# A change to a kernel

A Trainium2 kernel in raw Bass. Each change is traced through the code before it is run; then its result is given, and at the end why.

## The inputs

From the reference program:

~~~python
D_MODEL = 1024
BATCH = 1
SEQ = 1024
DEPTH = 1
BRANCH_WIDTH = D_MODEL // 2
N_BRANCHES = 3
GM_CHUNK = 128
GM_GROUPS = 8
GM_GROUP_DIM = BRANCH_WIDTH // GM_GROUPS
DN_HEADS = 4
DN_HEAD_DIM = BRANCH_WIDTH // DN_HEADS
DN_CHUNK = 64
CONV_WIDTH = 4
SB_HEADS = 8
SB_HEAD_DIM = BRANCH_WIDTH // SB_HEADS
SB_BLOCK = 128
D_FF = 4 * D_MODEL
NORM_EPS = 1e-6
PROJ_SIZES = (BRANCH_WIDTH, BRANCH_WIDTH, BRANCH_WIDTH, BRANCH_WIDTH, BRANCH_WIDTH, BRANCH_WIDTH, DN_HEADS, DN_HEADS, BRANCH_WIDTH, BRANCH_WIDTH, BRANCH_WIDTH, N_BRANCHES * D_MODEL)
P_IN = 9 * BRANCH_WIDTH + 2 * DN_HEADS + N_BRANCHES * D_MODEL
kernel_name = "hybrid_gated_gmlp_deltanet_stickbreaking"
_drawn_inputs = setup_inputs
def setup_inputs(seed: int = 0) -> dict:
    key = jax.random.key(seed)
    ks = jax.random.split(key, 16)
    f32 = jnp.float32
    nrm = lambda k, shp: jax.random.normal(k, shp, f32)
    x = nrm(ks[0], (BATCH, SEQ, D_MODEL))
    norm_g = 1.0 + 0.05 * nrm(ks[1], (DEPTH, 4, D_MODEL))
    w_in = nrm(ks[2], (DEPTH, D_MODEL, P_IN)) * D_MODEL ** -0.5
    b_in = 0.01 * nrm(ks[3], (DEPTH, P_IN))
    sgu_ln_g = 1.0 + 0.05 * nrm(ks[4], (DEPTH, BRANCH_WIDTH))
    sgu_ln_b = 0.01 * nrm(ks[5], (DEPTH, BRANCH_WIDTH))
    w_spatial = nrm(ks[6], (DEPTH, GM_GROUPS, GM_CHUNK, GM_CHUNK)) * GM_CHUNK ** -0.5
    b_spatial = 1.0 + 0.05 * nrm(ks[7], (DEPTH, GM_GROUPS, GM_CHUNK))
    conv_w = nrm(ks[8], (DEPTH, CONV_WIDTH, 3 * BRANCH_WIDTH)) * CONV_WIDTH ** -0.5
    a_log = jnp.log(jax.random.uniform(ks[9], (DEPTH, DN_HEADS), f32, 1.0, 16.0))
    dt = jnp.exp(jax.random.uniform(ks[10], (DEPTH, DN_HEADS), f32, float(np.log(1e-3)), float(np.log(1e-1))))
    dt_bias = dt + jnp.log(-jnp.expm1(-dt))
    dn_norm_g = 1.0 + 0.05 * nrm(ks[11], (DEPTH, DN_HEAD_DIM))
    w_branch = nrm(ks[12], (DEPTH, N_BRANCHES, BRANCH_WIDTH, D_MODEL)) * BRANCH_WIDTH ** -0.5
    w_out = nrm(ks[13], (DEPTH, D_MODEL, D_MODEL)) * D_MODEL ** -0.5
    w_ff1 = nrm(ks[14], (DEPTH, D_MODEL, D_FF)) * D_MODEL ** -0.5
    w_ff2 = nrm(ks[15], (DEPTH, D_FF, D_MODEL)) * D_FF ** -0.5
    return {"x": x, "norm_g": norm_g, "w_in": w_in, "b_in": b_in,
            "sgu_ln_g": sgu_ln_g, "sgu_ln_b": sgu_ln_b, "w_spatial": w_spatial, "b_spatial": b_spatial,
            "conv_w": conv_w, "a_log": a_log, "dt_bias": dt_bias, "dn_norm_g": dn_norm_g,
            "w_branch": w_branch, "w_out": w_out, "w_ff1": w_ff1, "w_ff2": w_ff2}
def setup_inputs(seed=0):
    import zlib
    import numpy as np
    out = dict(_drawn_inputs(seed))
    spreads = {}
    factors = {'b_in': 4.605, 'sgu_ln_g': 4.056, 'sgu_ln_b': 8.0, 'b_spatial': 2.834, 'dn_norm_g': 2.815}
    for name, (base, spread) in spreads.items():
        noise = np.random.default_rng([zlib.crc32(name.encode()), seed]).standard_normal(out[name].shape)
        drawn = base * np.exp(spread * noise) if base else spread * noise
        out[name] = jnp.asarray(drawn.astype(out[name].dtype))
    for name, factor in factors.items():
        out[name] = (out[name] * factor).astype(out[name].dtype)
    return out
~~~

## The kernel

This version passes the check below. Parts that the changes do not touch are left out, as marked.

~~~python
import concourse.bass as bass
from concourse import mybir
from contextlib import ExitStack
import numpy as np
P = 128
D = 1024
S = 1024
KT = D // P
HALF = 512
BW = 512
EPS = 1e-6
NCH = S // P
N_SB = 6
# ... lines 14 to 19 left out
N_PAIRS = 72
# ... lines 21 to 30 left out
N_CONST = C_LEV + N_LEV
V_NORM = 0
V_BIN = V_NORM + 32
V_LNG = V_BIN + 60
# ... lines 35 to 40 left out
V_BSP = V_BBD + 8
N_COLS = V_BSP + 4 * P
def hybrid_decoder_layer(nc, xT, w_stream, w_bd, w_spT, cols_in, consts_in, outT):
    f32, f32r, bf16 = mybir.dt.float32, mybir.dt.float32r, mybir.dt.bfloat16
    ACT, ALU = mybir.ActivationFunctionType, mybir.AluOpType
    ds = bass.ds
# ... lines 47 to 51 left out
    def sb(name, shape, dt=f32):
        return scope[0].enter_context(nc.sbuf_tensor(name, shape, dt))
    def sem(name):
        return top.enter_context(nc.semaphore(name))
    with top:
        consts = sb("consts", [P, N_CONST, P])
        cols = sb("cols", [P, N_COLS])
        ident = consts[:, C_ID, :]
        ones = sb("ones", [P, P])
        eps_tile = sb("eps", [P, 1])
        eps = eps_tile[:]
        up_incl, up_strict, lo_incl = consts[:, C_UPI, :], consts[:, C_UPS, :], consts[:, C_LOI, :]
        w_raw = [sb(f"w_raw{s}", [P, KT * P]) for s in range(2)]
        w_hi = [sb(f"w_hi{s}", [P, KT, P], f32r) for s in range(2)]
        w_lo = [sb(f"w_lo{s}", [P, KT, P], f32r) for s in range(2)]
        act_hi = sb("act_hi", [P, KT, S], f32r)
        act_lo = sb("act_lo", [P, KT, S], f32r)
        bd_g = sb("bd_g", [P, 4, NCH])
        bd_beta = sb("bd_beta", [P, 4, NCH])
        bd_gc = sb("bd_gc", [P, 4, NCH])
        bd_egc = sb("bd_egc", [P, 4, NCH])
        early = ExitStack()
# ... lines 74 to 85 stand in the diff
            bd = sb("bd", [P, NCH, 8])
            bt = [sb(f"bt{s}", [P, 4, NCH]) for s in range(5)]
        scope[0] = ExitStack()
# ... lines 89 to 127 left out
        with scope[0]:
            g_w = sb("g_w", [P, 8, P])
            g_v = sb("g_v", [P, 4, S])
# ... lines 131 to 140 stand in the diff
            y_hi = sb("y_hi", [P, 8, S], f32r)
            y_lo = sb("y_lo", [P, 8, S], f32r)
            m_acc = sb("m_acc", [P, 2, S])
# ... lines 144 to 148 left out
        with outer:
            scope[0] = outer
            mixed = sb("mixed", [P, KT, S])
            sum_sq = sb("sum_sq", [P, S])
            scope[0] = ExitStack()
            with scope[0]:
                n_sq = [sb(f"n_sq{s}", [P, S]) for s in range(3)]
                n_rstd = sb("n_rstd", [P, S])
                n_h = [sb(f"n_h{s}", [P, S]) for s in range(4)]
# ... lines 158 to 167 left out
        g_bank = [bank("gemm0"), bank("gemm1")]
        z_bank = [bank("z0"), bank("z1")]
        c_bank = bank("cumsum")
        o_bank = bank("attn_out")
        d_bank = [bank("dn0"), bank("dn1")]
        cum_bank = [c_bank, d_bank[0]]
        s_bank = [z_bank[0], z_bank[1], d_bank[1]]
        ones_set, cols_loaded = sem("ones_set"), sem("cols_loaded")
        loaded = sem("loaded")
        raw_loaded = [sem(f"raw_loaded{s}") for s in range(2)]
        hi_ready = [sem(f"hi_ready{s}") for s in range(2)]
        lo_ready = [sem(f"lo_ready{s}") for s in range(2)]
        blk_done = [sem(f"blk_done{s}") for s in range(2)]
        half_ready = sem("half_ready")
# ... lines 182 to 194 stand in the diff
        w_sq, w_added = sem("w_sq"), sem("w_added")
        dn_loaded, dn_conv, dn_silu, dn_sq = sem("dn_loaded"), sem("dn_conv"), sem("dn_silu"), sem("dn_sq")
        dn_chain = sem("dn_chain")
# ... lines 198 to 219 left out
        x1_ready = [sem(f"x1_ready{q}") for q in ("_even", "_odd")]
# ... lines 221 to 224 left out
        def tile_of(t, k):
            return t[:, ds(k, 1), :].rearrange("p k s -> p (k s)")
        def settle(eng):
            eng.sem_inc(apart, 1)
        def end_phase(eng, k):
            eng.drain().then_inc(phase, 1)
            eng.wait_ge(phase, 5 * k)
        def leave_phase(pe):
            pe.drain().then_inc(phase, 1)
# ... lines 234 to 249 stand in the diff
            t = slice(HALF * hf, HALF * hf + HALF)
            nc.tensor.matmul(g_bank[hf][:], w_hi[s][:, k, :], a_hi[:, k, t], start=(k == 0), stop=False)
            nc.tensor.matmul(g_bank[hf][:], w_hi[s][:, k, :], a_lo[:, k, t], start=False, stop=False)
            last = nc.tensor.matmul(g_bank[hf][:], w_lo[s][:, k, :], a_hi[:, k, t], start=False, stop=(k == KT - 1))
            if k == KT - 1:
                last.then_inc(half_ready if hf == 0 else blk_done[s], 1)
        def product_half(pe, n, s, hf, a_hi, a_lo, fills, ready=None):
            pe.wait_ge(bank_read[hf], 1 + fills)
            for k in range(KT):
                if ready is not None and hf == 0:
                    pe.wait_ge(*ready(k))
                product_step(pe, n, s, hf, k, a_hi, a_lo)
        def wait_half(eng, n, s, hf, halves):
            if hf == 0:
# ... lines 264 to 279 stand in the diff
        def sp_block(sp, n, s):
            load_weights(sp, n + 1, s)
            store_projection(sp, n, s)
        def act_block(act, n, s, func):
            take_projection(act, n, s, 0, func)
            take_projection(act, n, s, 1, func)
            split_hi(act, n + 1, s)
        def pe_block(pe, n, s, a_hi, a_lo, extra):
            for hf in range(2):
                product_half(pe, n, s, hf, a_hi, a_lo, 2 * n + s + extra)
# ... lines 290 to 293 left out
        def split_y_hi(act, p):
            act.wait_ge(y_ld[p // 2], 16)
            nc.scalar.activation(y_upper(p), y_lower(p).bitcast(f32), ACT.Copy).then_inc(yh_ready, 1)
        def split_y_lo(dve, p):
            dve.wait_ge(yh_ready, p + 1)
            nc.vector.tensor_tensor(y_lower(p), y_lower(p).bitcast(f32), y_upper(p).bitcast(f32), ALU.subtract).then_inc(yl_ready, 1)
# ... lines 300 to 324 left out
        def pe_beside(pe, b):
            for step in b.steps():
                blk, r = divmod(step, 16)
                hf, k = divmod(r, 8)
                n, s = b.n0 + blk // 2, blk % 2
                if k == 0:
                    pe.wait_ge(bank_read[hf], 1 + 2 * n + s)
                product_step(pe, n, s, hf, k, act_hi, act_lo)
        def act_beside(act, b):
            for step in b.steps():
                blk, r = divmod(step, 16)
                n, s = b.n0 + blk // 2, blk % 2
                if r == 7:
                    take_projection(act, n, s, 0, b.funcs[blk // 2])
                if r == 15:
                    take_projection(act, n, s, 1, b.funcs[blk // 2])
                    if b.funcs[blk // 2] == ACT.Gelu and s == 1:
                        exp_ln_tables()
                    split_hi(act, n + 1, s)
# ... lines 344 to 387 stand in the diff
                nc.scalar.activation(out[:, HALF * hf:HALF * hf + HALF], d_bank[hf][:], ACT.Ln, scale=scale, bias=eps).then_inc(ln_ready, 1)
            act.wait_ge(ln_ready, 2 * i + 2)
            nc.scalar.activation(out[:], out[:], ACT.Exp, scale=-0.5).then_inc(rstd_ready, 1)
# ... lines 391 to 416 left out
        def add_residual(ve, k):
            ve.wait_ge(n_chain, k + 1)
            ve.wait_ge(x_ld[k // 2], 16)
            ve.tensor_tensor(mixed[:, k, :], mixed[:, k, :], x_fin[:, k, :], ALU.add).then_inc(x1_ready[k % 2], 1)
        def add_output(ve, k):
            ve.wait_ge(n_chain, KT + k + 1)
            ve.wait_ge(x_ld[k // 2], 32)
            ve.tensor_tensor(x_fin[:, k, :], x_fin[:, k, :], mixed[:, k, :], ALU.add).then_inc(out_ready[k % 2], 1)
# ... lines 425 to 441 stand in the diff
                sp.wait_ge(stored[s], 1 + 16 * N_SB)
            end_phase(sp, 1)
            with sp.Fori(0, 4) as i:
# ... lines 445 to 452 left out
            for s in range(2):
                sp.wait_ge(stored[s], 1 + 16 * PAIR_DN)
# ... lines 455 to 474 left out
            for s in range(2):
                sp.wait_ge(stored[s], 1 + 16 * PAIR_SG)
# ... lines 477 to 493 left out
            for s in range(2):
                sp.wait_ge(stored[s], 1 + 16 * PAIR_BR)
            end_phase(sp, 4)
            for i in range(2):
                for q in range(6):
                    n, s = PAIR_BR + 3 * i + q // 2, q % 2
                    load_weights(sp, n + 1, s)
                    for r in range(4):
# ... lines 502 to 504 left out
                        if (i, q) != (0, 0) or r >= 2:
                            sp.wait_ge(bank_read[r % 2], 1 + 2 * PAIR_BR + 12 * i + 2 * q + r // 2)
                            load_gate(sp, i, q, r)
            end_phase(sp, 5)
            for r in range(4):
                sp.dma_start(x_fin[:, 2 * r:2 * r + 2, :], xT[2 * r:2 * r + 2].rearrange("k p s -> p k s")).then_inc(x_ld[r], 16)
# ... lines 511 to 513 left out
            for k in range(KT):
                sp.wait_ge(x1_ready[k % 2], k // 2 + 1)
                sp.dma_start(x1T[k], mixed[:, k, :]).then_inc(x1_st, 16)
            sp.wait_ge(x1_st, 16 * KT)
            end_phase(sp, 6)
            with sp.Fori(PAIR_FF, N_PAIRS - 1) as n:
                for s in range(2):
                    load_weights(sp, n + 1, s)
# ... lines 522 to 524 left out
            for k in range(KT):
                sp.wait_ge(out_ready[k % 2], k // 2 + 1)
                sp.dma_start(outT[k], x_fin[:, k, :]).then_inc(out_st, 16)
            sp.wait_ge(out_st, 16 * KT)
# ... lines 529 to 546 stand in the diff
            nc.scalar.activation(bd_beta[:], bd[:, :, 0:4].rearrange("p n h -> p h n"), ACT.Sigmoid).then_inc(small, 1)
            act.wait_ge(small, 6)
            nc.scalar.activation(bt[2][:], bt[1][:], ACT.Exp).then_inc(small, 1)
            act.wait_ge(small, 7)
            nc.scalar.activation(bt[2][:], bt[2][:], ACT.Ln, bias=1.0).then_inc(small, 1)
            for h in range(4):
                last = nc.scalar.activation(bt[3][:, h, :], cols[:, V_ALOG + h:V_ALOG + h + 1].broadcast_to([P, NCH]), ACT.Exp)
            last.then_inc(small, 1)
            act_block(act, N_SB - 1, 0, ACT.Identity)
            act.wait_ge(small, 12)
            nc.scalar.activation(bt[4][:], bd_gc[:], ACT.Exp).then_inc(small, 1)
# ... lines 558 to 563 left out
            with act.Fori(0, 4) as i:
                b = Beside(PAIR_AT + 2 * i, AT_SLOTS, (ACT.Identity,) * 2)
                act_beside(act, b)
                for hf in range(2):
                    act.wait_ge(at_vt, 2 * i + hf + 1)
                    nc.scalar.activation(a_v[:, 4 * hf:4 * hf + 4, :], z_bank[hf][:].rearrange("p (n c) -> p n c", c=P),
                                         ACT.Copy).then_inc(at_v, 1)
                def copy_z(y):
# ... lines 572 to 574 left out
                    nc.scalar.activation(a_z[y % 4][:, cols_of(y)], s_bank[y % 3][:, cols_of(y)], ACT.Copy, scale=0.125).then_inc(z_read, 1)
                def exp_z(y):
                    e = a_e[y % 3][:, cols_of(y)]
                    act.wait_ge(na_ready, NST * i + y + 1)
                    nc.scalar.activation(e, e, ACT.Exp).then_inc(e_ready, 1)
# ... lines 580 to 691 left out
            for b in range(4):
                for hf in range(2):
# ... lines 694 to 696 left out
                    nc.scalar.activation(g_vt[:, 4 * hf:4 * hf + 4, :], z_bank[hf][:].rearrange("p (n c) -> p n c", c=P), ACT.Copy).then_inc(g_act, 1)
# ... lines 698 to 703 left out
            for i in range(2):
                for q in range(6):
# ... lines 706 to 714 left out
                    if q % 3 == 2:
                        for dd in range(2):
# ... lines 717 to 719 left out
                            nc.scalar.activation(tile_of(act_hi, d), m_acc[:, dd, :], ACT.Copy).then_inc(mh_ready, 1)
            end_phase(act, 5)
            exp_ln_tables()
            with act.Fori(0, 4) as i:
                for s in range(2):
                    n = PAIR_OUT + i
                    for hf in range(2):
                        wait_half(act, n, s, hf, 2 * n + s + HALF_BRANCH)
                        settle(act)
                        nc.scalar.activation(tile_of(mixed, 2 * i + s)[:, HALF * hf:HALF * hf + HALF], g_bank[hf][:], ACT.Copy).then_inc(bank_read[hf], 1)
                    split_hi(act, n + 1, s)
                    act.wait_ge(w_added, 2 * i + s + 1)
                    for hf in range(2):
# ... lines 733 to 743 stand in the diff
                act.wait_ge(f_sqr, count)
                settle(act)
                nc.scalar.activation(tile_of(f_hi, blk)[:, HALF * hf:HALF * hf + HALF], f_t[hf][:], ACT.Copy).then_inc(f_hr, 1)
            def ff_group(g, last=False):
                with act.Fori(0, 4) as i:
                    for s in range(2):
                        n = PAIR_FF + 8 * g + i
                        for hf in range(2):
# ... lines 752 to 754 left out
                            nc.scalar.activation(f_t[hf][:], g_bank[hf][:], ACT.Relu).then_inc(bank_read[hf], 1)
                            ff_hi(2 * i + s, hf, c + 1)
                        split_hi(act, n + 1, s)
                def sum_squares(i, s):
                    for hf in range(2):
                        act.wait_ge(bank_read[hf], 1 + 2 * (PAIR_FF + 8 * g + 4 + i) + s + 1 + MIX_BRANCH)
                        act.wait_ge(w_added, 10 + 4 * i + 2 * s + hf)
                        settle(act)
                        nc.scalar.activation(f_sq[hf][:], tile_of(mixed, 2 * i + s)[:, HALF * hf:HALF * hf + HALF], ACT.Square).then_inc(w_sq, 1)
                with act.Fori(0, 3 if last else 4) as i:
                    for s in range(2):
                        split_hi(act, PAIR_FF + 8 * g + 4 + i + 1, s)
# ... lines 767 to 769 left out
                    for s in range(2):
                        sum_squares(3, s)
            with act.Fori(0, 3) as g:
# ... lines 773 to 788 stand in the diff
            for hf in range(2):
                t = slice(HALF * hf, HALF * hf + HALF)
                for k in range(KT):
                    nc.tensor.matmul(z_bank[hf][:], wbd_parts[:, k, :], act_hi[:, k, t], start=(k == 0), stop=False)
                    last = nc.tensor.matmul(z_bank[hf][:], wbd_parts[:, k, :], act_lo[:, k, t], start=False, stop=(k == KT - 1))
                last.then_inc(bd_mm, 1)
            for s in range(2):
                pe_block(pe, N_SB - 2, s, act_hi, act_lo, 0)
            pe.wait_ge(bdT_ready, 2)
# ... lines 798 to 804 left out
            nc.tensor.matmul(z_bank[1][:, 0:32], up_incl, bd_g[:].rearrange("p h n -> p (h n)"), start=True, stop=True).then_inc(bd_mm, 1)
# ... lines 806 to 980 left out
            for i in range(2):
                for q in range(6):
                    n, s = PAIR_BR + 3 * i + q // 2, q % 2
                    pe.wait_ge(lo_ready[s], n + 1)
                    for r in range(4):
                        dd, hf = divmod(r, 2)
                        t = slice(HALF * hf, HALF * hf + HALF)
                        pe.wait_ge(bank_read[hf], 1 + 2 * PAIR_BR + 12 * i + 2 * q + dd)
                        for k in range(4):
# ... lines 990 to 992 left out
                            nc.tensor.matmul(g_bank[hf][:], w_hi[s][:, kk, :], y_upper(y)[:, t], start=(k == 0), stop=False)
                            nc.tensor.matmul(g_bank[hf][:], w_hi[s][:, kk, :], y_lower(y)[:, t], start=False, stop=False)
                            last = nc.tensor.matmul(g_bank[hf][:], w_lo[s][:, kk, :], y_upper(y)[:, t], start=False, stop=(k == 3))
                        last.then_inc(half_ready if r < 3 else blk_done[s], 1)
            leave_phase(pe)
            with pe.Fori(0, 4) as i:
                for s in range(2):
                    n = PAIR_OUT + i
# ... lines 1001 to 1008 stand in the diff
                    for s in range(2):
# ... lines 1010 to 1016 stand in the diff
                        for hf in range(2):
                            product_half(pe, n, s, hf, f_hi, f_lo, 2 * n + s + MIX_BRANCH,
                                         ready=(lambda k: (f_lr, 1 + 16 * g + 2 * k + 2)) if s == 0 else None)
# ... lines 1020 to 1044 stand in the diff
            dve.wait_ge(small, 4)
            nc.vector.tensor_tensor(bt[0][:], bd[:, :, 4:8].rearrange("p n h -> p h n"),
                                    cols[:, V_DTB:V_DTB + 4, None].broadcast_to([P, 4, NCH]), ALU.add).then_inc(small, 1)
            dve.wait_ge(small, 5)
            nc.vector.scalar_tensor_tensor(bt[1][:], bt[0][:], -1.0, bt[0][:], ALU.mult, ALU.min).then_inc(small, 1)
            dve.wait_ge(small, 9)
# ... lines 1051 to 1062 stand in the diff
                def minus_abs(y):
                    t, z = cols_of(y), a_z[y % 4]
                    dve.wait_ge(z_read, NST * i + y + 1)
                    nc.vector.scalar_tensor_tensor(a_e[y % 3][:, t], z[:, t], -1.0, z[:, t], ALU.mult, ALU.min).then_inc(na_ready, 1)
                def softplus(y):
# ... lines 1068 to 1071 left out
                    nc.vector.scalar_tensor_tensor(a_sp[y % 3][:, t], a_z[y % 4][:, t], 0.0, a_e[y % 3][:, t],
                                                   ALU.max, ALU.add).then_inc(sp_ready, 1)
                def lower_sp(y):
                    t = cols_of(y)
                    dve.wait_ge(sp_hi_ready, NST * i + y + 1)
                    nc.vector.tensor_tensor(a_sp_lo[y % 4][:, t], a_sp[y % 3][:, t], a_sp_hi[y % 4][:, t].bitcast(f32),
                                            ALU.subtract).then_inc(sp_lo_ready, 1)
                def argument(y):
# ... lines 1080 to 1083 left out
                    nc.vector.tensor_tensor(a_A[u][(y // 2) % 2][:, t], a_z[y % 4][:, t], cum_bank[u][:, t], ALU.subtract).then_inc(arg_ready, 1)
# ... lines 1085 to 1199 left out
            for b in range(4):
# ... lines 1201 to 1208 left out
                for hf in range(2):
                    t = slice(HALF * hf, HALF * hf + HALF)
                    dve.wait_ge(g_pe, 10 + 4 * b + 2 + hf + 1)
                    bias = cols[:, None, V_BSP + P * b:V_BSP + P * b + P].broadcast_to([P, 4, P])
# ... lines 1213 to 1219 left out
            for i in range(2):
                for q in range(6):
                    n, s = PAIR_BR + 3 * i + q // 2, q % 2
                    for r in range(4):
                        dd, hf = divmod(r, 2)
                        acc = m_acc[:, dd, HALF * hf:HALF * hf + HALF]
                        if r < 3:
                            dve.wait_ge(half_ready, 2 * PAIR_BR + 18 * i + 3 * q + r + 1)
                        else:
                            dve.wait_ge(blk_done[s], n + 1)
                        uses = 12 * i + 2 * q + dd
                        dve.wait_ge(gate_sig[hf], uses + 1)
                        first = q % 3 == 0
# ... lines 1233 to 1237 left out
                        nc.vector.tensor_tensor(acc if first else m_t[:], g_bank[hf][:], gate[hf][:], ALU.mult).then_inc(bank_read[hf], 1)
                        if not first:
                            dve.wait_ge(bank_read[hf], 1 + 2 * PAIR_BR + uses + 1)
                            nc.vector.tensor_tensor(acc, acc, m_t[:], ALU.add).then_inc(m_added, 1)
# ... lines 1242 to 1245 left out
                    if q % 3 == 2:
                        for dd in range(2):
                            d = 4 * i + 2 * (q // 3) + dd
                            dve.wait_ge(mh_ready, d + 1)
                            nc.vector.tensor_tensor(tile_of(act_lo, d), m_acc[:, dd, :], tile_of(act_hi, d).bitcast(f32), ALU.subtract).then_inc(ml_ready, 1)
            end_phase(dve, 5)
            nc.vector.memset(sum_sq[:], 0.0).then_inc(w_added, 1)
            with dve.Fori(0, 4) as i:
                for s in range(2):
                    split_lo(dve, PAIR_OUT + i + 1, s)
# ... lines 1256 to 1269 stand in the diff
                    for s in range(2):
                        n = PAIR_FF + 8 * g + i
                        for hf in range(2):
                            c = 16 * g + 4 * i + 2 * s + hf
                            t = slice(HALF * hf, HALF * hf + HALF)
                            dve.wait_ge(bank_read[hf], 1 + 2 * n + s + 1 + MIX_BRANCH)
                            nc.vector.tensor_tensor(f_t[hf][:], f_t[hf][:], f_t[hf][:], ALU.mult).then_inc(f_sqr, 1)
                            dve.wait_ge(f_hr, c + 1)
                            nc.vector.tensor_tensor(tile_of(f_lo, 2 * i + s)[:, t], f_t[hf][:], tile_of(f_hi, 2 * i + s)[:, t].bitcast(f32),
                                                    ALU.subtract).then_inc(f_lr, 1)
                        split_lo(dve, n + 1, s)
                def add_pair(i, split):
                    for s in range(2):
                        n = PAIR_FF + 8 * g + 4 + i
                        for hf in range(2):
                            acc = tile_of(mixed, 2 * i + s)[:, HALF * hf:HALF * hf + HALF]
                            wait_half(dve, n, s, hf, 2 * n + s + HALF_BRANCH)
                            if first:
                                nc.vector.tensor_copy(acc, g_bank[hf][:]).then_inc(bank_read[hf], 1)
                            else:
                                nc.vector.tensor_tensor(acc, acc, g_bank[hf][:], ALU.add).then_inc(bank_read[hf], 1)
                        if split:
                            split_lo(dve, n + 1, s)
                        if last:
                            for hf in range(2):
# ... lines 1295 to 1297 left out
                                nc.vector.tensor_tensor(sum_sq[:, t], sum_sq[:, t], f_sq[hf][:], ALU.add).then_inc(w_added, 1)
                if last:
                    nc.vector.memset(sum_sq[:], 0.0).then_inc(w_added, 1)
                with dve.Fori(0, 3 if last else 4) as i:
                    add_pair(i, True)
                if last:
                    add_pair(3, False)
            ff_group(0, first=True)
            with dve.Fori(1, 3) as g:
# ... lines 1307 to 1313 stand in the diff
                if k % 2 == 0:
                    add_output(nc.vector, k)
        @block.gpsimd
# ... lines 1317 to 1324 stand in the diff
                for lev in range(1, N_LEV):
                    for g in range(2):
                        c = slice(4 * g, 4 * g + 4)
# ... lines 1328 to 1331 left out
                        nc.gpsimd.tensor_tensor(d_B[:, c, :], d_at[:, c, :], consts[:, None, C_LEV + lev, :].broadcast_to([P, 4, P]),
                                                ALU.mult).then_inc(dn_b[g], 1)
                    if lev == 1:
                        for g in range(2):
# ... lines 1336 to 1338 left out
                            nc.gpsimd.tensor_tensor(q3, q3, d_eg[:, c, :], ALU.mult).then_inc(dn_q, 1)
            end_phase(pool, 3)
            pool.wait_ge(gw_load, 16)
            nc.gpsimd.tensor_tensor(g_w[:], g_w[:], up_incl[:, None, :].broadcast_to([P, 8, P]), ALU.mult).then_inc(g_masked, 1)
            end_phase(pool, 4)
            end_phase(pool, 5)
# ... lines 1345 to 1351 stand in the diff
                add_output(nc.gpsimd, k)
def kernel(x, norm_g, w_in, b_in, sgu_ln_g, sgu_ln_b, w_spatial, b_spatial, conv_w, a_log, dt_bias, dn_norm_g,
           w_branch, w_out, w_ff1, w_ff2):
# ... lines 1355 to 1376 left out
    w_stream = np.ascontiguousarray(np.concatenate(stream).reshape(N_PAIRS, 2, P, KT * P))
# ... lines 1378 to 1383 left out
    cols = np.concatenate([
# ... lines 1385 to 1390 left out
    consts = np.stack([p == c, p <= c, p < c, p >= c, *levels], axis=1).astype(np.float32)
# ... lines 1392 to 1407 left out
~~~

## The check

Each version is built for the chip and then run in the instruction-level simulator with its race detector on. The run must end, and the outputs must be finite and agree with the reference within bounds. A version can fail by a data race, a semaphore race, a deadlock, NaN or inf, wrong values, a read of memory that it has not written, or a refusal by the build. The simulator fills memory that was never written with NaN and refuses most reads of bytes that still belong to an earlier tile. The race detector takes semaphore waits and drains, with what follows from them, as order. Queue order serves between TensorE's matmuls and transposes, except in the row-tile case below; on another engine it does not order a compute instruction's write after an earlier compute instruction's read, whatever the distance. It also counts as data races, when nothing orders them, two engines on one PSUM bank and 32-partition quadrant, reads included; two matmuls from different row tiles of one tiling mode into one bank and quadrant; and two Pool instructions in which different Q7 cores both read or both write the same 16 partitions, the cores being counted from each operand's start partition. A wait on an engine's compute instruction covers its earlier compute instructions. Most reads of SBUF or PSUM bytes last written under another tensor's name are refused, padding included.

## Change 1, to the kernel above

~~~diff
--- before.py
+++ after.py
@@ -74,12 +74,15 @@
         early.__enter__()
         scope[0] = early
         stage = [sb(f"stage{s}", [P, S]) for s in range(2)]
+        rstd0 = sb("rstd0", [P, S])
         scope[0] = ExitStack()
         with scope[0]:
             x_sb = sb("x_sb", [P, KT, S])
-            sq0 = [sb(f"sq0_{s}", [P, S]) for s in range(3)]
-            rstd0 = sb("rstd0", [P, S])
-            hbuf = [sb(f"hbuf{s}", [P, S]) for s in range(4)]
+            sq0 = [sb(f"sq0_{s}", [P, HALF]) for s in range(3)]
+            sum0 = sb("sum0", [P, S])
+            f_raw = [sb(f"f_raw{s}", [P, KT * P]) for s in range(2)]
+            fw_hi = [sb(f"fw_hi{s}", [P, KT, P], f32r) for s in range(2)]
+            fw_lo = [sb(f"fw_lo{s}", [P, KT, P], f32r) for s in range(2)]
             wbd = sb("wbd", [P, KT, 8])
             wbd_parts = sb("wbd_parts", [P, KT, P], f32r)
             bdT = sb("bdT", [16, S])
@@ -131,10 +134,10 @@
             g_u = sb("g_u", [P, 4, S])
             g_sq = [sb(f"g_sq{s}", [P, HALF]) for s in range(2)]
             g_mean = sb("g_mean", [P, S])
-            g_rstd = sb("g_rstd", [P, S])
             g_vt = sb("g_vt", [P, NCH, P])
             g_n = sb("g_n", [P, S])
             g_y = [sb(f"g_y{s}", [P, S]) for s in range(2)]
+        g_rstd = g_mean
         early.close()
         scope[0] = ExitStack()
         with scope[0]:
@@ -182,13 +185,17 @@
         bank_read = [sem(f"bank_read{s}") for s in range(2)]
         stored = [sem(f"stored{s}") for s in range(2)]
         staged = [sem(f"staged{s}") for s in range(2)]
+        scaled = [sem(f"scaled{s}") for s in range(2)]
         apart = sem("apart")
         phase = sem("phase")
         sq_ready, sq_used, ss_ready = sem("sq_ready"), sem("sq_used"), sem("ss_ready")
         ln_ready, rstd_ready = sem("ln_ready"), sem("rstd_ready")
+        g_loaded = sem("g_loaded")
+        x_hi, x_lo, x_sq, x_sum = sem("x_hi"), sem("x_lo"), sem("x_sq"), sem("x_sum")
+        x_ss, x_ln, x_root = sem("x_ss"), sem("x_ln"), sem("x_root")
         h_ready, hh_ready = sem("h_ready"), sem("hh_ready")
         hl_ready = [sem(f"hl_ready{q}") for q in ("_even", "_odd")]
-        x_in = [sem(f"x_in{r}") for r in range(4)]
+        x_in = [sem(f"x_in{r}") for r in range(8)]
         gw_load, gu_load = sem("gw_load"), sem("gu_load")
         small = sem("small")
         bd_mm, wbd_zero, bdT_ready = sem("bd_mm"), sem("wbd_zero"), sem("bdT_ready")
@@ -234,16 +241,18 @@
         def load_weights(sp, n, s, first=False):
             if not first:
                 sp.wait_ge(lo_ready[s], n)
-            sp.dma_start(w_raw[s][:], w_stream[n, s]).then_inc(raw_loaded[s], 16)
-        def split_hi(act, n, s, first=False):
+            sp.dma_start((f_raw if first else w_raw)[s][:], w_stream[n, s]).then_inc(raw_loaded[s], 16)
+        def split_hi(act, n, s, first=False, free=False):
             act.wait_ge(raw_loaded[s], 16 * n + 16)
-            if not first:
+            if not (first or free):
                 act.wait_ge(blk_done[s], n)
-            nc.scalar.activation(w_hi[s][:], w_raw[s][:].rearrange("p (k c) -> p k c", k=KT), ACT.Copy).then_inc(hi_ready[s], 1)
-        def split_lo(dve, n, s):
+            raw, hi = (f_raw, fw_hi) if first else (w_raw, w_hi)
+            nc.scalar.activation(hi[s][:], raw[s][:].rearrange("p (k c) -> p k c", k=KT), ACT.Copy).then_inc(hi_ready[s], 1)
+        def split_lo(dve, n, s, first=False):
             dve.wait_ge(hi_ready[s], n + 1)
-            nc.vector.tensor_tensor(w_lo[s][:], w_raw[s][:].rearrange("p (k c) -> p k c", k=KT),
-                                    w_hi[s][:].bitcast(f32), ALU.subtract).then_inc(lo_ready[s], 1)
+            raw, hi, lo = (f_raw, fw_hi, fw_lo) if first else (w_raw, w_hi, w_lo)
+            nc.vector.tensor_tensor(lo[s][:], raw[s][:].rearrange("p (k c) -> p k c", k=KT),
+                                    hi[s][:].bitcast(f32), ALU.subtract).then_inc(lo_ready[s], 1)
         def product_step(pe, n, s, hf, k, a_hi, a_lo):
             if hf == 0 and k == 0:
                 pe.wait_ge(lo_ready[s], n + 1)
@@ -264,16 +273,20 @@
                 eng.wait_ge(half_ready, halves + 1)
             else:
                 eng.wait_ge(blk_done[s], n + 1)
+        def scale_projection(dve, n, s, hf, src=None):
+            wait_half(dve, n, s, hf, 2 * n + s)
+            if hf == 0:
+                dve.wait_ge(stored[s], 1 + 16 * n)
+            settle(dve)
+            t = slice(HALF * hf, HALF * hf + HALF)
+            nc.vector.tensor_tensor(stage[s][:, t], g_bank[hf][:], rstd0[:, t], ALU.mult).then_inc(bank_read[hf], 1)
         def take_projection(act, n, s, hf, func):
-            wait_half(act, n, s, hf, 2 * n + s)
-            if hf == 0:
-                act.wait_ge(stored[s], 1 + 16 * n)
+            act.wait_ge(bank_read[hf], 1 + 2 * n + s + 1)
             settle(act)
-            nc.scalar.activation(stage[s][:, HALF * hf:HALF * hf + HALF], g_bank[hf][:], func,
-                                 bias=cols[:, ds(V_BIN + 2 * n + s, 1)]).then_inc(bank_read[hf], 1)
+            t = slice(HALF * hf, HALF * hf + HALF)
+            nc.scalar.activation(stage[s][:, t], stage[s][:, t], func, bias=cols[:, ds(V_BIN + 2 * n + s, 1)]).then_inc(staged[s], 1)
         def store_projection(sp, n, s):
-            sp.wait_ge(bank_read[0], 1 + 2 * n + s + 1)
-            sp.wait_ge(bank_read[1], 1 + 2 * n + s + 1)
+            sp.wait_ge(staged[s], 2 * n + 2)
             sp.dma_start(pT[2 * n + s], stage[s][:]).then_inc(stored[s], 16)
         def exp_ln_tables():
             nc.scalar.preload_act_table_set("natural_log_exp_and_others")
@@ -344,44 +357,46 @@
         def dve_beside(dve, b):
             for step in b.steps():
                 blk, r = divmod(step, 16)
+                n, s = b.n0 + blk // 2, blk % 2
+                if r == 7:
+                    scale_projection(dve, n, s, 0)
                 if r == 15:
-                    split_lo(dve, b.n0 + blk // 2 + 1, blk % 2)
-        def norm_squares(act, i, src, buf, ready, after=lambda k: None):
+                    scale_projection(dve, n, s, 1)
+                    split_lo(dve, n + 1, s)
+        def norm_squares(act, src, buf, ready):
             for k in range(KT):
                 act.wait_ge(*ready(k))
                 if k >= 3:
-                    act.wait_ge(sq_used, 4 * i + k - 2)
-                elif i:
-                    act.wait_ge(ss_ready, i)
+                    act.wait_ge(sq_used, k - 2)
+                else:
+                    act.wait_ge(ss_ready, 1)
                 nc.scalar.activation(buf[k % 3][:], src(k), ACT.Square).then_inc(sq_ready, 1)
-                after(k)
-        def norm_products(pe, i, buf):
-            for hf in range(2):
-                if i:
-                    pe.wait_ge(ln_ready, 2 * i)
+        def norm_products(pe, buf):
+            pe.wait_ge(ln_ready, 2)
             for k in range(KT):
-                pe.wait_ge(sq_ready, 4 * i + k + 1)
+                pe.wait_ge(sq_ready, k + 1)
                 for hf in range(2):
                     last = nc.tensor.matmul(d_bank[hf][:], ones[:], buf[k % 3][:, HALF * hf:HALF * hf + HALF], start=(k == 0), stop=(k == KT - 1))
                 last.then_inc(sq_used if k < KT - 1 else ss_ready, 1)
         def loop_sums(pe, i, added):
             pe.wait_ge(w_added, added)
-            pe.wait_ge(ln_ready, 2 * i)
+            if i:
+                pe.wait_ge(ln_ready, 2 * i)
             for hf in range(2):
                 last = nc.tensor.matmul(d_bank[hf][:], ones[:], sum_sq[:, HALF * hf:HALF * hf + HALF], start=True, stop=True)
             last.then_inc(ss_ready, 1)
-        def lower_part(ve, i, k, buf):
-            ve.wait_ge(hh_ready, KT * min(i, 1) + k + 1)
+        def lower_part(ve, k, buf):
+            ve.wait_ge(hh_ready, k + 1)
             ve.tensor_tensor(act_lo[:, k, :], buf[k % 4][:], act_hi[:, k, :].bitcast(f32), ALU.subtract).then_inc(hl_ready[k % 2], 1)
-        def normalised(dve, i, src, gain, rstd, buf):
+        def normalised(dve, src, gain, rstd, buf):
             for k in range(KT + 1):
                 if k < KT:
                     if k >= 4:
-                        dve.wait_ge(hl_ready[k % 2], 4 * min(i, 1) + k // 2 - 1)
+                        dve.wait_ge(hl_ready[k % 2], k // 2 - 1)
                     nc.vector.scalar_tensor_tensor(buf[k % 4][:], src[:, k, :], cols[:, gain + k:gain + k + 1], rstd[:],
                                                    ALU.mult, ALU.mult).then_inc(h_ready, 1)
                 if k % 2:
-                    lower_part(nc.vector, i, k - 1, buf)
+                    lower_part(nc.vector, k - 1, buf)
         def norm_root(act, i, out, scale=1.0 / D):
             act.wait_ge(ss_ready, i + 1)
             for hf in range(2):
@@ -425,17 +440,24 @@
         block = top.enter_context(nc.Block())
         @block.sync
         def _(sp):
-            for r in range(4):
-                sp.dma_start(x_sb[:, 2 * r:2 * r + 2, :], xT[2 * r:2 * r + 2].rearrange("k p s -> p k s")).then_inc(x_in[r], 16)
-                if r in (1, 2):
-                    load_weights(sp, 0, r - 1, first=True)
-            sp.dma_start(cols[:], cols_in).then_inc(cols_loaded, 16)
-            sp.dma_start(wbd[:], w_bd).then_inc(loaded, 16)
-            sp.dma_start(consts[:], consts_in).then_inc(loaded, 16)
+            sp.dma_start(cols[:, 0:V_LNG], cols_in[:, 0:V_LNG]).then_inc(g_loaded, 16)
+            for r in range(8):
+                hf, q = divmod(r, 4)
+                t = slice(HALF * hf, HALF * hf + HALF)
+                sp.dma_start(x_sb[:, 2 * q:2 * q + 2, t], xT[2 * q:2 * q + 2, :, t].rearrange("k p s -> p k s")).then_inc(x_in[r], 16)
+                if r in (0, 1):
+                    load_weights(sp, 0, r, first=True)
             for one in (*bank_read, *stored, dn_yst, w_added, *dn_taken, *y_stored, z_ready, dn_chain, ml_ready, av_read, f_lr):
                 sp.sem_inc(one, 1)
             sp.sem_inc(av_done, 2)
-            with sp.Fori(0, N_SB) as i:
+            sp.dma_start(cols[:, V_LNG:], cols_in[:, V_LNG:]).then_inc(cols_loaded, 16)
+            for s in range(2):
+                load_weights(sp, 1, s)
+            sp.dma_start(wbd[:], w_bd).then_inc(loaded, 16)
+            sp.dma_start(consts[:], consts_in).then_inc(loaded, 16)
+            for s in range(2):
+                store_projection(sp, 0, s)
+            with sp.Fori(1, N_SB) as i:
                 for s in range(2):
                     sp_block(sp, i, s)
             for s in range(2):
@@ -529,18 +551,41 @@
         @block.scalar
         def _(act):
             exp_ln_tables()
-            norm_squares(act, 0, lambda k: x_sb[:, k, :], sq0, ready=lambda k: (x_in[k // 2], 16),
-                         after=lambda k: split_hi(act, 0, k - 4, first=True) if k in (4, 5) else None)
-            act.wait_ge(ones_set, 2)
-            norm_root(act, 0, rstd0)
-            for k in range(KT):
-                act.wait_ge(h_ready, k + 1)
-                nc.scalar.activation(act_hi[:, k, :], hbuf[k % 4][:], ACT.Copy).then_inc(hh_ready, 1)
+            act.wait_ge(g_loaded, 16)
+            def root0(hf):
+                t = slice(HALF * hf, HALF * hf + HALF)
+                act.wait_ge(x_ss, hf + 1)
+                nc.scalar.activation(rstd0[:, t], d_bank[hf][:], ACT.Ln, scale=1.0 / D, bias=eps).then_inc(x_ln, 1)
+                act.wait_ge(x_ln, hf + 1)
+                nc.scalar.activation(rstd0[:, t], rstd0[:, t], ACT.Exp, scale=-0.5).then_inc(x_root, 1)
+            for hf in range(2):
+                t = slice(HALF * hf, HALF * hf + HALF)
+                for k in range(KT):
+                    act.wait_ge(x_in[4 * hf + k // 2], 16)
+                    nc.scalar.activation(act_hi[:, k, t], x_sb[:, k, t], ACT.Copy, scale=cols[:, V_NORM + k:V_NORM + k + 1]).then_inc(x_hi, 1)
+                    if k == 0:
+                        nc.scalar.activation(sum0[:, t], x_sb[:, k, t], ACT.Square).then_inc(x_sq, 1)
+                    else:
+                        c = 7 * hf + k - 1
+                        if c >= 3:
+                            act.wait_ge(x_sum, c - 2)
+                        nc.scalar.activation(sq0[c % 3][:], x_sb[:, k, t], ACT.Square).then_inc(x_sq, 1)
+                    if hf == 0 and k in (1, 2):
+                        split_hi(act, 0, k - 1, first=True)
+                    if hf and k == 2:
+                        act.wait_ge(ones_set, 2)
+                        root0(0)
+                    if hf and k in (4, 5):
+                        split_hi(act, 1, k - 4, free=True)
+            root0(1)
             act.wait_ge(loaded, 32)
             nc.scalar.activation(wbd_parts[:], ident[:, None, :].broadcast_to([P, KT, P]), ACT.Copy, scale=0.0).then_inc(wbd_zero, 1)
             act.wait_ge(wbd_zero, 1)
             nc.scalar.activation(wbd_parts[:, :, 0:8], wbd[:], ACT.Copy).then_inc(small, 1)
-            with act.Fori(0, N_SB - 1) as i:
+            for hf in range(2):
+                for s in range(2):
+                    take_projection(act, 0, s, hf, ACT.Identity)
+            with act.Fori(1, N_SB - 1) as i:
                 for s in range(2):
                     act_block(act, i, s, ACT.Identity)
             act.wait_ge(small, 3)
@@ -733,11 +778,11 @@
                         act.wait_ge(bank_read[hf], 1 + 2 * n + s + 1 + MIX_BRANCH)
                     settle(act)
                     nc.scalar.activation(n_sq[s][:], tile_of(mixed, 2 * i + s), ACT.Square).then_inc(w_sq, 1)
+            norm_root(act, 0, n_rstd)
+            norm_squares(act, lambda k: mixed[:, k, :], n_sq, ready=lambda k: (x1_ready[k % 2], k // 2 + 1))
             norm_root(act, 1, n_rstd)
-            norm_squares(act, 2, lambda k: mixed[:, k, :], n_sq, ready=lambda k: (x1_ready[k % 2], k // 2 + 1))
-            norm_root(act, 2, n_rstd)
             for k in range(KT):
-                act.wait_ge(h_ready, KT + k + 1)
+                act.wait_ge(h_ready, k + 1)
                 nc.scalar.activation(act_hi[:, k, :], n_h[k % 4][:], ACT.Copy).then_inc(hh_ready, 1)
             end_phase(act, 6)
             def ff_hi(blk, hf, count):
@@ -773,16 +818,38 @@
                 ff_group(g)
             ff_group(3, last=True)
             end_phase(act, 7)
-            norm_root(act, 3, n_rstd)
+            norm_root(act, 2, n_rstd)
         @block.tensor
         def _(pe):
             pe.wait_ge(ones_set, 1)
-            norm_products(pe, 0, sq0)
-            pe.wait_ge(loaded, 32)
+            def sum0_product(hf):
+                t = slice(HALF * hf, HALF * hf + HALF)
+                pe.wait_ge(x_sum, 7 * hf + 7)
+                nc.tensor.matmul(d_bank[hf][:], ones[:], sum0[:, t], start=True, stop=True).then_inc(x_ss, 1)
+            first_banks = (g_bank, z_bank)
             for hf in range(2):
-                product_half(pe, 0, 0, hf, act_hi, act_lo, 0, ready=lambda k: (hl_ready[k % 2], k // 2 + 1))
-            pe_block(pe, 0, 1, act_hi, act_lo, 0)
-            with pe.Fori(1, N_SB - 2) as i:
+                pe.wait_ge(bank_read[hf], 1)
+                t = slice(HALF * hf, HALF * hf + HALF)
+                for k in range(KT):
+                    pe.wait_ge(x_lo, KT * hf + k + 1)
+                    for s in range(2):
+                        if hf == 0 and k == 0:
+                            pe.wait_ge(lo_ready[s], 1)
+                        o = first_banks[s][hf][:]
+                        nc.tensor.matmul(o, fw_hi[s][:, k, :], act_hi[:, k, t], start=(k == 0), stop=False)
+                        nc.tensor.matmul(o, fw_hi[s][:, k, :], act_lo[:, k, t], start=False, stop=False)
+                        last = nc.tensor.matmul(o, fw_lo[s][:, k, :], act_hi[:, k, t], start=False, stop=(k == KT - 1))
+                        if k == KT - 1:
+                            last.then_inc(half_ready if hf == 0 else blk_done[s], 1)
+                    if hf and k == 2:
+                        sum0_product(0)
+            sum0_product(1)
+            for s in range(2):
+                for hf in range(2):
+                    pe.wait_ge(bank_read[hf], 1 + 2 + s)
+                    for k in range(KT):
+                        product_step(pe, 1, s, hf, k, act_hi, act_lo)
+            with pe.Fori(2, N_SB - 2) as i:
                 for s in range(2):
                     pe_block(pe, i, s, act_hi, act_lo, 0)
             pe.wait_ge(small, 2)
@@ -1001,8 +1068,8 @@
                     for hf in range(2):
                         product_half(pe, n, s, hf, act_hi, act_lo, 2 * n + s + MIX_BRANCH,
                                      ready=(lambda k: (ml_ready, 1 + k + 1)) if s == 0 else None)
-            loop_sums(pe, 1, 10)
-            norm_products(pe, 2, n_sq)
+            loop_sums(pe, 0, 10)
+            norm_products(pe, n_sq)
             leave_phase(pe)
             def ff_group(g):
                 with pe.Fori(0, 4) as i:
@@ -1010,7 +1077,7 @@
                         n = PAIR_FF + 8 * g + i
                         for hf in range(2):
                             product_half(pe, n, s, hf, act_hi, act_lo, 2 * n + s + MIX_BRANCH,
-                                         ready=(lambda k: (hl_ready[k % 2], 4 + k // 2 + 1)) if s == 0 else None)
+                                         ready=(lambda k: (hl_ready[k % 2], k // 2 + 1)) if s == 0 else None)
                 with pe.Fori(0, 4) as i:
                     for s in range(2):
                         n = PAIR_FF + 8 * g + 4 + i
@@ -1020,25 +1087,53 @@
             with pe.Fori(0, 4) as g:
                 ff_group(g)
             leave_phase(pe)
-            loop_sums(pe, 3, 11 + 16)
+            loop_sums(pe, 2, 11 + 16)
         @block.vector
         def _(dve):
-            for s in range(2):
-                split_lo(dve, 0, s)
+            for hf in range(2):
+                t = slice(HALF * hf, HALF * hf + HALF)
+                for k in range(KT):
+                    dve.wait_ge(x_hi, KT * hf + k + 1)
+                    nc.vector.scalar_tensor_tensor(act_lo[:, k, t], x_sb[:, k, t], cols[:, V_NORM + k:V_NORM + k + 1], act_hi[:, k, t].bitcast(f32),
+                                                   ALU.mult, ALU.subtract).then_inc(x_lo, 1)
+                    if k:
+                        c = 7 * hf + k - 1
+                        dve.wait_ge(x_sq, KT * hf + k + 1)
+                        if k >= 2:
+                            dve.wait_ge(x_sum, c)
+                        nc.vector.tensor_tensor(sum0[:, t], sum0[:, t], sq0[c % 3][:], ALU.add).then_inc(x_sum, 1)
+                    if hf == 0 and k in (1, 2):
+                        split_lo(dve, 0, k - 1, first=True)
             dve.wait_ge(cols_loaded, 16)
-            dve.wait_ge(rstd_ready, 1)
-            normalised(dve, 0, x_sb, V_NORM, rstd0, hbuf)
+            def scale_first(hf, s):
+                t = slice(HALF * hf, HALF * hf + HALF)
+                if s == 0:
+                    dve.wait_ge(x_root, hf + 1)
+                if hf == 0:
+                    dve.wait_ge(half_ready, s + 1)
+                else:
+                    dve.wait_ge(blk_done[s], 1)
+                nc.vector.tensor_tensor(stage[s][:, t], (g_bank if s == 0 else z_bank)[hf][:], rstd0[:, t], ALU.mult).then_inc(bank_read[hf], 1)
+            for hf in range(2):
+                split_lo(dve, 1, hf)
+                for s in range(2):
+                    scale_first(hf, s)
             dve.wait_ge(loaded, 32)
             dve.wait_ge(small, 1)
             nc.vector.tensor_tensor(wbd_parts[:, :, 8:16], wbd[:], wbd_parts[:, :, 0:8].bitcast(f32), ALU.subtract).then_inc(small, 1)
-            with dve.Fori(0, N_SB - 2) as i:
+            def dve_block(n, s):
+                for hf in range(2):
+                    scale_projection(dve, n, s, hf)
+                split_lo(dve, n + 1, s)
+            with dve.Fori(1, N_SB - 2) as i:
                 for s in range(2):
-                    split_lo(dve, i + 1, s)
+                    dve_block(i, s)
             for hf in range(2):
+                t = slice(HALF * hf, HALF * hf + HALF)
                 dve.wait_ge(bd_mm, hf + 1)
-                nc.vector.tensor_copy(bdT[:, HALF * hf:HALF * hf + HALF], z_bank[hf][0:16, :]).then_inc(bdT_ready, 1)
+                nc.vector.tensor_tensor(bdT[:, t], z_bank[hf][0:16, :], rstd0[0:16, t], ALU.mult).then_inc(bdT_ready, 1)
             for s in range(2):
-                split_lo(dve, N_SB - 1, s)
+                dve_block(N_SB - 2, s)
             dve.wait_ge(bd_mm, 3)
             nc.vector.tensor_tensor(bd[:], c_bank[:, 0:64].rearrange("p (n c) -> p n c", c=8),
                                     cols[:, None, V_BBD:V_BBD + 8].broadcast_to([P, NCH, 8]), ALU.add).then_inc(small, 1)
@@ -1051,12 +1146,12 @@
             nc.vector.scalar_tensor_tensor(bt[0][:], bt[0][:], 0.0, bt[2][:], ALU.max, ALU.add).then_inc(small, 1)
             dve.wait_ge(small, 10)
             nc.vector.scalar_tensor_tensor(bd_g[:], bt[0][:], -1.0, bt[3][:], ALU.mult, ALU.mult).then_inc(small, 1)
-            split_lo(dve, N_SB, 0)
+            dve_block(N_SB - 1, 0)
             dve.wait_ge(bd_mm, 4)
             nc.vector.tensor_copy(bd_gc[:].rearrange("p h n -> p (h n)"), z_bank[1][:, 0:32]).then_inc(small, 1)
             dve.wait_ge(small, 13)
             nc.vector.tensor_tensor(bd_egc[:], bt[4][:], bd_beta[:], ALU.mult).then_inc(small, 1)
-            split_lo(dve, N_SB, 1)
+            dve_block(N_SB - 1, 1)
             end_phase(dve, 1)
             with dve.Fori(0, 4) as i:
                 b = Beside(PAIR_AT + 2 * i, AT_SLOTS, (ACT.Identity,) * 2)
@@ -1256,14 +1351,14 @@
                     dve.wait_ge(w_sq, 2 * i + s + 1)
                     dve.wait_ge(w_added, 2 * i + s + 2)
                     nc.vector.tensor_tensor(sum_sq[:], sum_sq[:], n_sq[s][:], ALU.add).then_inc(w_added, 1)
-            dve.wait_ge(rstd_ready, 2)
+            dve.wait_ge(rstd_ready, 1)
             for k in range(KT):
                 nc.vector.scalar_tensor_tensor(mixed[:, k, :], mixed[:, k, :], cols[:, V_NORM + 8 + k:V_NORM + 9 + k], n_rstd[:],
                                                ALU.mult, ALU.mult).then_inc(n_chain, 1)
                 if k % 2 == 0:
                     add_residual(nc.vector, k)
-            dve.wait_ge(rstd_ready, 3)
-            normalised(dve, 2, mixed, V_NORM + 16, n_rstd, n_h)
+            dve.wait_ge(rstd_ready, 2)
+            normalised(dve, mixed, V_NORM + 16, n_rstd, n_h)
             end_phase(dve, 6)
             def ff_group(g, first=False, last=False):
                 with dve.Fori(0, 4) as i:
@@ -1307,7 +1402,7 @@
                 ff_group(g)
             ff_group(3, last=True)
             end_phase(dve, 7)
-            dve.wait_ge(rstd_ready, 4)
+            dve.wait_ge(rstd_ready, 3)
             for k in range(KT):
                 nc.vector.scalar_tensor_tensor(mixed[:, k, :], mixed[:, k, :], cols[:, V_NORM + 24 + k:V_NORM + 25 + k], n_rstd[:],
                                                ALU.mult, ALU.mult).then_inc(n_chain, 1)
@@ -1317,8 +1412,6 @@
         def _(pool):
             nc.gpsimd.memset(ones[:], 1.0).then_inc(ones_set, 1)
             nc.gpsimd.memset(eps, EPS).then_inc(ones_set, 1)
-            for k in range(1, KT, 2):
-                lower_part(nc.gpsimd, 0, k, hbuf)
             end_phase(pool, 1)
             end_phase(pool, 2)
             with pool.Fori(0, 4) as i:
@@ -1345,7 +1438,7 @@
             for k in range(1, KT, 2):
                 add_residual(nc.gpsimd, k)
             for k in range(1, KT, 2):
-                lower_part(nc.gpsimd, 2, k, n_h)
+                lower_part(nc.gpsimd, k, n_h)
             end_phase(pool, 6)
             end_phase(pool, 7)
             for k in range(1, KT, 2):
~~~

### Trace

**Step 1. Inventory, in diff order.**
- Allocation: `rstd0` moves to the `early` scope. `sq0` shrinks to HALF, `hbuf` goes, and `sum0`, `f_raw`, `fw_hi`, `fw_lo` arrive.
- `g_rstd` becomes an alias of `g_mean`.
- Semaphores: `scaled`, `g_loaded` and seven `x_*` are new; `x_in` grows to 8.
- `split_hi`, `split_lo`, `load_weights` take their own buffers for the first pair. `scale_projection` (DVE) now reads `g_bank`; `take_projection` (ACT) works in place on `stage`; the store waits on `staged`.
- `dve_beside` gains scaling at r = 7 and 15. The norm helpers lose index 0 and are renumbered.
- SP, ACT, PE, DVE and Pool startup code is rewritten; `bdT` is multiplied by `rstd0`.

**Step 2. Space and operands.** The first scope held 12+4+16 = 32 KiB in the replaced buffers. It now holds 6+4+8+8+8 = 34 KiB, plus `rstd0` 4 KiB in `early`. Printed tensors there: weights 24, activations 64, `stage` 8, `rstd0` 4, `x_sb` 32, new buffers 34, `wbd_parts` and `bdT` 8, with about 10 for constants and columns. That is near 184 KiB, under 208. The attention and DN scopes grow by 4 KiB and their sums are left out. The DVE products take one PSUM input and one SBUF input, and write SBUF. The [P,1] scale on ACT's Copy is a permitted scale operand.

**Step 3. Are the gains in `cols` loaded before use?** ACT waits `g_loaded` 16, covering columns 0..91, which include V_NORM and V_BIN. DVE has no such wait, but its first read follows `dve.wait_ge(x_hi, 1)`, and ACT raises that after its own wait. ACT reads V_ALOG after `small` 6 and 7; those counts include DVE increments made after `cols_loaded` 16. Covered.

**Step 4. The squares ring.** c runs 0..6 for hf 0 and 7..13 for hf 1. At c = 3 ACT overwrites slot 0 after `x_sum` ≥ 1, meaning add 0 is done. At c = 7 it needs 5 (add 4, slot 1), and at c = 13 it needs 11 (add 10). DVE's add c waits `x_sq` = 8hf+k+1, whose count also covers the k = 0 write into `sum0`, and `x_sum` ≥ c. The exception is k = 1, which is the half's first add and touches only its own half. No overlap remains.

**Step 5. Can startup lock?** ACT at hf 1, k = 2 enters `root0(0)` and needs `x_ss` 1. PE gives it after its hf 1, k = 2 step, needing `x_lo` 11 and `x_sum` 7. `x_lo` 11 needs `x_hi` 11, and ACT issued that Copy before `root0(0)`. DVE's preceding k = 1 add needs `x_sq` 10, issued too. PE's `lo_ready[s]` 1 comes from DVE at k = 1, 2 of hf 0, fed by ACT's `split_hi` there. At k = 4, 5 ACT needs `raw_loaded[s]` 32; SP loads pair 1 after `lo_ready[s]` 1, with no earlier wait. DVE then needs `hi_ready[0]` 2, which follows. `root0(1)` needs `x_ss` 2 from `x_sum` 14, the last add. The startup runs through.

**Step 6. Pair 0 banks and `stage`.** s = 0 uses `g_bank`, s = 1 `z_bank`. PE raises `half_ready` to 1 then 2, and `blk_done[s]` to 1. `scale_first(0,0)` waits 1, `(0,1)` waits 2, and hf 1 waits `blk_done[s]` 1. `bank_read[hf]` goes 1→2→3. ACT waits 2 for s = 0 and 3 for s = 1, which matches. PE's pair 1 waits 3 then 4; the fourth count comes from `dve_block(1, 0)`. Could SP's initial increment and DVE's compete for PE's wait of 1? No: DVE's follows products issued after that wait. The later write of `z_bank` for `bd` follows PE waits on `bank_read` past 3, hence after the z reads.

**Step 7. Weight reuse.** Pair 1 fills `w_hi`, never used before, so `free=True` drops nothing needed. Pair 2 waits `blk_done[s]` 2, the end of pair 1. `w_lo` pair 2 follows through `hi_ready` 3. SP's reload of `w_raw[s]` waits `lo_ready[s]` 2.

**Step 8. Steady blocks.** For n = 1, s = 0: DVE waits `half_ready` 3 and `stored[0]` 17, then raises `bank_read[0]` to 4; ACT waits 1+2+1 = 4. `staged[0]` reaches 4, and SP wants 2·1+2 = 4. For n = 5, s = 1: `half_ready` 12, `bank_read` 13, `staged` 12, which agree. DVE scales both halves before `split_lo(n+1)`; ACT takes both before `split_hi(n+1)`; no cycle. DVE's `bdT` work needs `bd_mm`, issued before PE block 4, and DVE's block 4 follows it. Block (5,0) sits on DVE after the small chain and on ACT after its `small` work. DVE's `small` 13 wait is met by ACT's printed follow-up, which waits for `small` 12, which DVE has already supplied.

**Step 9. Is the value right?** rstd depends on the token, which is the free axis of the product, so multiplying after the matmul equals normalising before it. The bias comes after, in ACT. `act_lo` is x·g minus `act_hi`, the remainder. The 16 rows of `bdT`, high and low parts alike, get the same factor before V_BBD is added.

**Step 10. Renumbered norms.** `loop_sums(0)` brings `ss_ready` to 1, `norm_root(0)` `ln_ready` to 2 and `rstd_ready` to 1. `norm_products` waits 2 and brings `ss_ready` to 2; `norm_root(1)` makes 4 and 2. `loop_sums(2)` waits `ln_ready` 4, and `norm_root(2)` makes `rstd_ready` 3. DVE waits 1, 2, 3. The `n_sq` slots are free because `loop_sums` waited `w_added` 10. `h_ready`, `hh_ready` and `hl_ready` now start at zero in this phase and their waits are k+1, k+1 and, for `hl_ready`, k//2-1 in `normalised` and k//2+1 on PE. They agree, Pool included.

**Step 11. Beside phases.** ACT at r = 7 now waits for DVE's scaling, a new edge. ACT calls `act_beside` first in the attention loop; DVE's first call is in a left-out line. A mismatch in slot placement could lock, but no printed line shows one. `rstd0` and `stage` stay allocated until `early.close()`, after the last projection scope.

**Step 12. Alias.** `g_rstd = g_mean` is sound if the mean is dead once values are centred. Those lines are left out, and no printed line reads the mean late.

**Step 13. Weighing.** No printed count, bank or buffer fails. The riskiest new access is DVE overwriting `stage[s]` while its store may still read it. `dve.wait_ge(stored[s], 1 + 16 * n)` closes that, with `staged` before each store. What remains is the unseen slot order and the alias. The forecast is a pass.

Verdict before the run: it passes the check (chance of passing: 67 in 100).

### Result

The version passed the check.

## Why change 1 passed

A near version failed with a semaphore race:

~~~text
SemaphoreRace: Activation (I-775) waits for semaphore $112 bank_read0 >= 2, which can be met by SP (I-70) (incremented it to 1), DVE (I-6192) (incremented it to 2) and also by DVE (I-6192) (incremented it to 2), DVE (I-6194) (incremented it to 3): on hardware the wait may pass after either.
~~~

From that version to this one:

~~~diff
--- before.py
+++ after.py
@@ -135,8 +135,8 @@
             g_sq = [sb(f"g_sq{s}", [P, HALF]) for s in range(2)]
             g_mean = sb("g_mean", [P, S])
-            g_rstd = sb("g_rstd", [P, S])
             g_vt = sb("g_vt", [P, NCH, P])
             g_n = sb("g_n", [P, S])
             g_y = [sb(f"g_y{s}", [P, S]) for s in range(2)]
+        g_rstd = g_mean
         early.close()
         scope[0] = ExitStack()
@@ -448,4 +448,7 @@
                 if r in (0, 1):
                     load_weights(sp, 0, r, first=True)
+            for one in (*bank_read, *stored, dn_yst, w_added, *dn_taken, *y_stored, z_ready, dn_chain, ml_ready, av_read, f_lr):
+                sp.sem_inc(one, 1)
+            sp.sem_inc(av_done, 2)
             sp.dma_start(cols[:, V_LNG:], cols_in[:, V_LNG:]).then_inc(cols_loaded, 16)
             for s in range(2):
@@ -453,7 +456,4 @@
             sp.dma_start(wbd[:], w_bd).then_inc(loaded, 16)
             sp.dma_start(consts[:], consts_in).then_inc(loaded, 16)
-            for one in (*bank_read, *stored, dn_yst, w_added, *dn_taken, *y_stored, z_ready, dn_chain, ml_ready, av_read, f_lr):
-                sp.sem_inc(one, 1)
-            sp.sem_inc(av_done, 2)
             for s in range(2):
                 store_projection(sp, 0, s)
@@ -829,4 +829,5 @@
             first_banks = (g_bank, z_bank)
             for hf in range(2):
+                pe.wait_ge(bank_read[hf], 1)
                 t = slice(HALF * hf, HALF * hf + HALF)
                 for k in range(KT):
~~~

The fragile place is `bank_read[0]`. SP starts it at 1 with `sp.sem_inc(one, 1)`, and DVE's two `scale_first` products for `hf` 0 raise it to 2 and 3. ACT's `take_projection` for pair 0, `s` = 0 waits for 2 before it works in place on `stage[0]`.

In the near version PE started pair 0 without waiting on `bank_read`, and SP raised the start values only after its pair 1 loads. Nothing ordered SP's increment before DVE's. So 2 could mean SP plus DVE's I-6192, or both DVE's I-6192 and I-6194. The message names that pair of explanations.

The passing version has `pe.wait_ge(bank_read[hf], 1)` before each half. Only SP can meet it: DVE's first increment on that semaphore follows `half_ready` or `blk_done`, which PE raises after the wait. SP's increment therefore precedes every DVE one, and 2 has one meaning. The rule, that a wait must not be satisfiable by different unordered increments, comes from the message.

Moving the `sem_inc` loop ahead of the pair 1 loads means PE's new wait does not sit behind SP's wait on `lo_ready`. By the code, the PE wait alone fixes the order; that variant was not run.

On a chip. No chip run of this version is shown, and a pass in the simulator leaves that open.

The trace in hindsight. The forecast was right. Step 6 decided it: it asked whether SP's start increment and DVE's could compete, and closed this with the PE wait that DVE's work follows. It put the question to PE's wait for 1 rather than ACT's wait for 2, but the same edge settles both. Step 13 named the reuse of `stage` as the riskiest access, while the near version broke on `bank_read`. Step 2's ten KiB for constants and columns was a guess, as the values that N_CONST and N_COLS are built from are left out. Steps 11 and 12 rested on left-out lines; the pass settles the slot placement and the `g_rstd = g_mean` alias for the simulator.

To carry over. When a semaphore gets its start value from one engine and later counts from another, check for each wait that every increment it does not count is ordered after the wait or after the increments it counts, the start increment included, especially when startup code bypasses the helper that held that wait.
